# Moving the attention-phase PSUM evacuations (logits, transposed values, attention outputs) from the vector engine to the scalar engine, with `tok_read` shared by both engines and the vector engine's page scoring re-placed

A Trainium2 kernel in raw Bass, reviewed for correctness before it was run.

## The reference

~~~python
import math
import jax, jax.numpy as jnp
from jax import lax
import numpy as np
D_MODEL = 2048
BATCH = 1
SEQ = 512
DEPTH = 1
DEC_BATCH = 8
DEC_SEQ = 1
PAST_LEN = 1024
PAGE_SIZE = 128
MIX_WIDTH = D_MODEL
HEAD_DIM = 128
SB_HEADS = (MIX_WIDTH // 2) // HEAD_DIM
CM_DIM = 128
CM_HEADS = (MIX_WIDTH - SB_HEADS * HEAD_DIM) // CM_DIM
SB_W = SB_HEADS * HEAD_DIM
CM_W = CM_HEADS * CM_DIM
IN_W = 3 * SB_W + 2 * CM_W
CHUNK = 128
Q_BLOCK = 128
D_FF = ((8 * D_MODEL // 3 + 255) // 256) * 256
PLE_DIM = 256
EPS = 1e-6
SB_SCALE = 1.0 / math.sqrt(HEAD_DIM)
SB_BIAS_MIN = 2.0
SB_BIAS_MAX = 8.0
kernel_name = "hymba_stickbreak_chunkmlp_decode_step"
def rmsnorm(x, g):
    xf = x.astype(jnp.float32)
    y = xf * lax.rsqrt(jnp.mean(xf * xf, axis=-1, keepdims=True) + EPS)
    return (y * g.astype(jnp.float32)).astype(x.dtype)
def layernorm(x, g, b):
    xf = x.astype(jnp.float32)
    mu = jnp.mean(xf, axis=-1, keepdims=True)
    xc = xf - mu
    y = xc * lax.rsqrt(jnp.mean(xc * xc, axis=-1, keepdims=True) + EPS)
    return (y * g.astype(jnp.float32) + b.astype(jnp.float32)).astype(x.dtype)
def mixer_inputs(h, g_mix, w_in, g_q, g_k, sgu_ln_g, sgu_ln_b):
    B, L, _ = h.shape
    z = rmsnorm(h, g_mix) @ w_in
    q, k, v, u, vc = jnp.split(z, [SB_W, 2 * SB_W, 3 * SB_W, 3 * SB_W + CM_W], axis=-1)
    q = rmsnorm(q.reshape(B, L, SB_HEADS, HEAD_DIM), g_q)
    k = rmsnorm(k.reshape(B, L, SB_HEADS, HEAD_DIM), g_k)
    v = v.reshape(B, L, SB_HEADS, HEAD_DIM)
    u = jax.nn.gelu(u, approximate=False).reshape(B, L, CM_HEADS, CM_DIM)
    vc = jax.nn.gelu(vc, approximate=False).reshape(B, L, CM_HEADS, CM_DIM)
    vc = layernorm(vc, sgu_ln_g, sgu_ln_b)
    return q, k, v, u, vc
def stick_breaking(q, k, v, sb_bias, q_pos, k_pos):
    z = jnp.einsum('bqhd,bkhd->bhqk', q.astype(jnp.float32), k.astype(jnp.float32)) * SB_SCALE
    z = z + sb_bias.astype(jnp.float32)[None, :, None, None]
    causal = k_pos[None, :] < q_pos[:, None]
    log_keep = jnp.where(causal, jax.nn.log_sigmoid(-z), 0.0)
    after = lax.cumsum(log_keep, axis=3, reverse=True) - log_keep
    a = jnp.where(causal, jnp.exp(jax.nn.log_sigmoid(z) + after), 0.0)
    return jnp.einsum('bhqk,bkhd->bqhd', a, v.astype(jnp.float32)).astype(v.dtype)
def stick_breaking_prompt(q, k, v, sb_bias):
    B, L, H, D = q.shape
    nb = L // Q_BLOCK
    qb = q.reshape(B, nb, Q_BLOCK, H, D).transpose(1, 0, 2, 3, 4)
    pos = jnp.arange(L, dtype=jnp.int32)
    qpos_b = pos.reshape(nb, Q_BLOCK)
    out = lax.map(lambda args: stick_breaking(args[0], k, v, sb_bias, args[1], pos), (qb, qpos_b))
    return out.transpose(1, 0, 2, 3, 4).reshape(B, L, H, D)
def chunk_mlp(u, vn, w_s, b_s):
    B, L, H, D = vn.shape
    pad = (-L) % CHUNK
    vp = jnp.pad(vn, ((0, 0), (0, pad), (0, 0), (0, 0)))
    nc = (L + pad) // CHUNK
    vch = vp.reshape(B, nc, CHUNK, H, D)
    mask = jnp.tril(jnp.ones((CHUNK, CHUNK), dtype=bool))
    wm = jnp.where(mask[None], w_s, 0.0)
    mixed = jnp.einsum('hts,bcshd->bcthd', wm, vch) + b_s.T[:, :, None]
    mixed = mixed.reshape(B, nc * CHUNK, H, D)[:, :L]
    return (u * mixed).astype(u.dtype)
def layer_out(h, o_sb, o_cm, p, g_out_sb, g_out_cm, w_out, g_ffn, w_gate, w_up, w_down,
              g_ple, w_ple_gate, w_ple_proj):
    B, L, _ = h.shape
    o = jnp.concatenate([rmsnorm(o_sb.reshape(B, L, SB_W), g_out_sb),
                         rmsnorm(o_cm.reshape(B, L, CM_W), g_out_cm)], axis=-1)
    h = h + o @ w_out
    f = rmsnorm(h, g_ffn)
    h = h + (jax.nn.silu(f @ w_gate) * (f @ w_up)) @ w_down
    h = h + jax.nn.sigmoid(rmsnorm(h, g_ple) @ w_ple_gate) * (p @ w_ple_proj)
    return h
def setup_inputs(seed: int = 0) -> dict:
    key = jax.random.key(seed)
    ks = jax.random.split(key, 32)
    n_pages = PAST_LEN // PAGE_SIZE
    n_used = DEC_BATCH * n_pages
    n_phys = n_used + max(1, n_used // 4)
    def nrm(k, shape, s):
        return jax.random.normal(k, shape, jnp.float32) * s
    def gain(k, shape):
        return 1.0 + 0.1 * jax.random.normal(k, shape, jnp.float32)
    page_table = jax.random.permutation(ks[4], n_phys)[:n_used].reshape(DEC_BATCH, n_pages).astype(jnp.int32)
    sb_bias = (-jnp.linspace(SB_BIAS_MIN, SB_BIAS_MAX, SB_HEADS, dtype=jnp.float32)[None, :]
               + nrm(ks[25], (DEPTH, SB_HEADS), 0.1))
    return {
        "x_prompt": nrm(ks[0], (BATCH, SEQ, D_MODEL), 1.0),
        "x_sample": nrm(ks[1], (DEC_BATCH, DEC_SEQ, D_MODEL), 1.0),
        "cache_k": nrm(ks[2], (DEPTH, n_phys, PAGE_SIZE, SB_HEADS, HEAD_DIM), 1.0),
        "cache_v": nrm(ks[3], (DEPTH, n_phys, PAGE_SIZE, SB_HEADS, HEAD_DIM), 1.0),
        "page_table": page_table,
        "p_prompt": nrm(ks[5], (DEPTH, BATCH, SEQ, PLE_DIM), 1.0),
        "p_sample": nrm(ks[6], (DEPTH, DEC_BATCH, DEC_SEQ, PLE_DIM), 1.0),
        "g_mix": gain(ks[7], (DEPTH, D_MODEL)),
        "w_in": nrm(ks[8], (DEPTH, D_MODEL, IN_W), D_MODEL ** -0.5),
        "g_q": gain(ks[9], (DEPTH, HEAD_DIM)),
        "g_k": gain(ks[10], (DEPTH, HEAD_DIM)),
        "sb_bias": sb_bias,
        "sgu_ln_g": gain(ks[11], (DEPTH, CM_HEADS, CM_DIM)),
        "sgu_ln_b": nrm(ks[12], (DEPTH, CM_HEADS, CM_DIM), 0.02),
        "w_s": nrm(ks[13], (DEPTH, CM_HEADS, CHUNK, CHUNK), CHUNK ** -0.5),
        "b_s": gain(ks[14], (DEPTH, CM_HEADS, CHUNK)),
        "g_out_sb": gain(ks[15], (DEPTH, SB_W)),
        "g_out_cm": gain(ks[16], (DEPTH, CM_W)),
        "w_out": nrm(ks[17], (DEPTH, MIX_WIDTH, D_MODEL), MIX_WIDTH ** -0.5),
        "g_ffn": gain(ks[18], (DEPTH, D_MODEL)),
        "w_gate": nrm(ks[19], (DEPTH, D_MODEL, D_FF), D_MODEL ** -0.5),
        "w_up": nrm(ks[20], (DEPTH, D_MODEL, D_FF), D_MODEL ** -0.5),
        "w_down": nrm(ks[21], (DEPTH, D_FF, D_MODEL), D_FF ** -0.5),
        "g_ple": gain(ks[22], (DEPTH, D_MODEL)),
        "w_ple_gate": nrm(ks[23], (DEPTH, D_MODEL, D_MODEL), D_MODEL ** -0.5),
        "w_ple_proj": nrm(ks[24], (DEPTH, PLE_DIM, D_MODEL), PLE_DIM ** -0.5),
    }
def reference(x_prompt, x_sample, cache_k, cache_v, page_table, p_prompt, p_sample,
              g_mix, w_in, g_q, g_k, sb_bias, sgu_ln_g, sgu_ln_b, w_s, b_s, g_out_sb, g_out_cm,
              w_out, g_ffn, w_gate, w_up, w_down, g_ple, w_ple_gate, w_ple_proj):
    dec_b, dec_len = x_sample.shape[0], x_sample.shape[1]
    past_len = page_table.shape[1] * cache_k.shape[2]
    q_pos_s = past_len + jnp.arange(dec_len, dtype=jnp.int32)
    k_pos_s = jnp.arange(past_len + dec_len, dtype=jnp.int32)
    hp, hs = x_prompt, x_sample
    kp_l, vp_l, ks_l, vs_l, cs_l = [], [], [], [], []
    for i in range(DEPTH):
        qp, kp, vp, up, cp = mixer_inputs(hp, g_mix[i], w_in[i], g_q[i], g_k[i], sgu_ln_g[i], sgu_ln_b[i])
        o_sb_p = stick_breaking_prompt(qp, kp, vp, sb_bias[i])
        o_cm_p = chunk_mlp(up, cp, w_s[i], b_s[i])
        hp = layer_out(hp, o_sb_p, o_cm_p, p_prompt[i], g_out_sb[i], g_out_cm[i], w_out[i],
                       g_ffn[i], w_gate[i], w_up[i], w_down[i], g_ple[i], w_ple_gate[i], w_ple_proj[i])
        qs, kn, vn, us, cs = mixer_inputs(hs, g_mix[i], w_in[i], g_q[i], g_k[i], sgu_ln_g[i], sgu_ln_b[i])
        k_past = cache_k[i][page_table].reshape(dec_b, past_len, SB_HEADS, HEAD_DIM)
        v_past = cache_v[i][page_table].reshape(dec_b, past_len, SB_HEADS, HEAD_DIM)
        k_all = jnp.concatenate([k_past.astype(kn.dtype), kn], axis=1)
        v_all = jnp.concatenate([v_past.astype(vn.dtype), vn], axis=1)
        o_sb_s = stick_breaking(qs, k_all, v_all, sb_bias[i], q_pos_s, k_pos_s)
        o_cm_s = chunk_mlp(us, cs, w_s[i], b_s[i])
        hs = layer_out(hs, o_sb_s, o_cm_s, p_sample[i], g_out_sb[i], g_out_cm[i], w_out[i],
                       g_ffn[i], w_gate[i], w_up[i], w_down[i], g_ple[i], w_ple_gate[i], w_ple_proj[i])
        kp_l.append(kp)
        vp_l.append(vp)
        ks_l.append(kn)
        vs_l.append(vn)
        cs_l.append(cs)
    k_prompt_new = jnp.stack(kp_l)
    v_prompt_new = jnp.stack(vp_l)
    k_sample_new = jnp.stack(ks_l)
    v_sample_new = jnp.stack(vs_l)
    chunk_v_sample = jnp.stack(cs_l)
    return (hp, hs, k_prompt_new, v_prompt_new, k_sample_new, v_sample_new, chunk_v_sample)
_drawn_inputs = setup_inputs
def setup_inputs(seed=0):
    import zlib
    import numpy as np
    out = dict(_drawn_inputs(seed))
    spreads = {}
    factors = {'sgu_ln_b': 2.908, 'g_ple': 4.359}
    for name, (base, spread) in spreads.items():
        noise = np.random.default_rng([zlib.crc32(name.encode()), seed]).standard_normal(out[name].shape)
        drawn = base * np.exp(spread * noise) if base else spread * noise
        out[name] = __import__('jax').numpy.asarray(drawn.astype(out[name].dtype))
    for name, factor in factors.items():
        out[name] = (out[name] * factor).astype(out[name].dtype)
    return out
~~~

## The kernel before

This version passed the check below.

Parts that the change does not touch are left out, as marked.

~~~python
from contextlib import ExitStack
import concourse.bass as bass
from concourse import mybir
F32 = mybir.dt.float32
F32R = mybir.dt.float32r
I32 = mybir.dt.int32
ALU = mybir.AluOpType
ACT = mybir.ActivationFunctionType
P = 128
D_MODEL = 2048
PROMPT = 512
SAMPLES = 8
TOK = PROMPT + SAMPLES
HALF = TOK // 2
HEADS = 8
PAGES = 8
N_PHYS = 80
D_FF = 5632
EPS = 1e-6
SCALE = float(P) ** -0.5
KT = D_MODEL // P
SLOTS = 16
FFN_GROUP = 4
FFN_CHUNKS = D_FF // P // FFN_GROUP
U_MLP = HEADS
U_KV = U_MLP + 2 * HEADS
U_OUT = U_KV + 2 * HEADS
U_OUT_SB = U_OUT + 8
U_FFN = U_OUT_SB + 8
U_LOOP = U_FFN + 2 * FFN_GROUP
CHUNK_UNITS = 3 * FFN_GROUP
U_LAST_DOWN = U_LOOP + CHUNK_UNITS * (FFN_CHUNKS - 1)
U_PROJ = U_LAST_DOWN + FFN_GROUP
U_GATE = U_PROJ + 2
UNITS = U_GATE + KT
T_OUT = U_OUT
T_OUT_SB = T_OUT + KT
T_FFN = T_OUT_SB + KT
T_LOOP = T_FFN + 2 * FFN_GROUP
CHUNK_TILES = 2 * FFN_GROUP + KT
T_LAST_DOWN = T_LOOP + CHUNK_TILES * (FFN_CHUNKS - 1)
T_PROJ = T_LAST_DOWN + KT
T_GATE = T_PROJ + KT
# ... lines 44 to 58 left out
X_PIECES = [0, 2, 4, 8, 12, 16]
POOL_SQUARES = 6
X_SQUARES = KT - POOL_SQUARES
POOL_LO = 2
CONSTS = 11
RING = 2
CM_ROOT = U_OUT - 2
SB_ROOT = U_OUT + 4
SB_SPLITS = {SB_ROOT: range(0, 2), SB_ROOT + 1: range(2, 5), SB_ROOT + 2: range(5, HEADS)}
K_PERIOD = 10
K_PER = 3
N_PAGES = SAMPLES * PAGES
LAST_K = [K_PERIOD + (PAGES * b + PAGES - 1) // K_PER for b in range(SAMPLES)]
SUM_END = [p + 1 + (p + 1) % 2 for p in LAST_K]
REDUCE_END = [18, 22, 25, 28, 31, 34, 37, 40]
DIAG = lambda kb: slice(kb * P, (kb + 1) * P)
OFF = {0: 512, 1: 1024, 2: 896}
CELLS = 1280
# ... lines 77 to 81 left out
def build(nc, w_units, x_t, p_t, cache_k, cache_v, page_table, g_mix, g_out, g_ffn, g_ple, g_q, g_k,
          ln_g, ln_b, w_s_t, b_s, sb_bias, w_s00, y_t, k_t, v_t, chunk_v_t):
    q_rows_dram = nc.dram_tensor("q_rows_dram", (SAMPLES, HEADS * P), F32, kind="Internal").ap()
    with ExitStack() as ctx:
        def sb(name, shape, dt=F32, where=ctx):
            return where.enter_context(nc.sbuf_tensor(name, shape, dt))
        def sem(name):
            return ctx.enter_context(nc.semaphore(name))
# ... lines 90 to 108 left out
        H_KEYS, H_PAGES = 6, 12
# ... lines 110 to 158 left out
        out_ps = ctx.enter_context(nc.psum_tensor("out_ps", [P, 4, 512], F32))
        pair_ps = ctx.enter_context(nc.psum_tensor("pair_ps", [P, 2, 512], F32))
        tok_ps = ctx.enter_context(nc.psum_tensor("tok_ps", [P, 512], F32))
        mix_ps = ctx.enter_context(nc.psum_tensor("mix_ps", [P, 512], F32))
# ... lines 163 to 233 left out
        q_rows_ready = sem("q_rows_ready")
        turned = sem("turned")
        mixed = sem("mixed")
        z_ready = sem("z_ready")
        later_ready = sem("later_ready")
        later_s_ready = sem("later_s_ready")
        av_ready = sem("av_ready")
        o_s_ready = sem("o_s_ready")
        tok_jobs = []
        for u in range(U_OUT + 2):
            if U_MLP + 2 <= u <= U_KV and u % 2 == 0 or U_KV + 2 <= u <= U_OUT and u % 2 == 0:
                tok_jobs.append(("turn", u))
            if U_KV + 3 <= u <= U_OUT + 1 and u % 2 == 1:
                tok_jobs.append(("av", u))
            if u in REDUCE_END:
                tok_jobs.append(("reduce", u))
            if u in SUM_END:
                tok_jobs.append(("later", u))
        def reads_before(kind, u):
            return tok_jobs.index((kind, u))
        block = ctx.enter_context(nc.Block())
        @block.sync
        def _(sp):
            def load_unit(u):
                if u in (2, 3):
                    sp.wait_ge(lo_done, u - 1)
                    sp.wait_ge(pool_lo_done, u - 1)
                elif u > 3:
# ... lines 262 to 297 left out
            for u in range(U_FFN):
                load_unit(u + 2)
                if u == K_PERIOD - 1:
                    sp.wait_ge(pair_read, 1)
                    sp.dma_start(q_rows_dram, acc[0:SAMPLES, :]).then_inc(q_rows_out, 16)
                    sp.wait_ge(q_rows_out, 16)
# ... lines 304 to 306 left out
                if U_KV + 2 <= u <= U_OUT and u % 2 == 0:
                    i = (u - U_KV - 2) // 2
                    sp.wait_ge(norm_done, 2 * HEADS + i + 1)
                    sp.dma_start(k_t[i], k_head[:, :]).then_inc(k_out, 16)
                    sp.wait_ge(out_read, U_KV + 2 * i + 2)
                    sp.dma_start(v_t[i], y[:, 1, :]).then_inc(v_out, 16)
                if u == U_KV + 2:
# ... lines 314 to 318 left out
                if u == REDUCE_END[-1] + 2:
                    sp.wait_ge(tok_read, reads_before("reduce", REDUCE_END[-1]) + 1)
                    sp.dma_start(h[:, H_KEYS:H_PAGES, :], x_t[:, H_KEYS:H_PAGES, :]).then_inc(h_in[1], 16)
                if u == U_OUT + 3:
                    sp.wait_ge(av_ready, HEADS)
                    sp.wait_ge(sb_sum_done, 1)
                    sp.dma_start(h[:, H_PAGES:KT, :], x_t[:, H_PAGES:KT, :]).then_inc(h_in[2], 16)
# ... lines 326 to 340 left out
        def _(pool):
# ... lines 342 to 394 left out
            def add_page(j):
# ... lines 396 to 399 left out
                if pg == 0:
# ... lines 401 to 405 left out
                    pool.tensor_tensor(acc[:, :].rearrange("p (h d) -> p h d", h=HEADS), values, weights,
                                       ALU.mult).then_inc(v_used, 1)
                else:
                    chained(pool.tensor_tensor(values, values, weights, ALU.mult))
# ... lines 410 to 430 left out
            for _, kind, i in sorted(jobs):
# ... lines 432 to 436 left out
                else:
                    pool.wait_ge(tok_read, reads_before("av", U_KV + 3 + 2 * i) + 1)
                    add_squares(q[:, i, 0:PROMPT], sb_r, slice(0, PROMPT))
            pool.wait_ge(tok_read, reads_before("reduce", REDUCE_END[-1]) + 1)
            for i in range(HEADS):
                add_squares(q[:, i, PROMPT:TOK], sb_r, slice(PROMPT, TOK),
# ... lines 443 to 455 left out
        def _(act):
# ... lines 457 to 462 left out
            def high_w(u, j):
                cols = slice(j * 8 * P, (j + 1) * 8 * P)
                act.activation(w_hi[:, u % 2, cols], w_raw[:, u % 2, cols], ACT.Copy).then_inc(hi_done, 1)
            def split_w(u, it=0, landed=0, tiles=0):
                act.wait_ge(w_in[u % 2], it * landed + 16 * (u // 2 + 1))
# ... lines 468 to 471 left out
            def split(dst, src, gain):
                act.activation(dst, src, ACT.Copy, scale=gain).then_inc(x_hi_done, 1)
            def root(n, features, dst):
                act.wait_ge(x_sum_ready, n + 1)
                act.activation(halves(dst), pair, ACT.Sqrt, bias=eps[:, 0:1], scale=1.0 / features)\
                    .then_inc(root_done, 1)
            def rstd(n):
                act.wait_ge(ms_ready, n + 1)
                act.activation(halves(sq[:, :]), pair, ACT.Ln, bias=eps[:, 0:1], scale=1.0 / P)\
                    .then_inc(ln_done, 1)
                act.wait_ge(ln_done, n + 1)
                act.activation(sq[:, :], sq[:, :], ACT.Exp, scale=-0.5).then_inc(rstd_done, 1)
            def square_head(n, src):
                if n:
                    act.wait_ge(norm_done, n)
                act.activation(sq[:, :], src, ACT.Square).then_inc(sq_done, 1)
            def soften(jobs):
                for l, zz, _ in jobs:
                    chained(act.activation(l, zz, ACT.Abs))
                for l, _, _ in jobs:
                    chained(act.activation(l, l, ACT.Exp, scale=-1.0))
                for l, _, done in jobs:
                    act.activation(l, l, ACT.Ln, bias=one[:, 0:1]).then_inc(done, 1)
            def weights_of_sample(u):
                if u - 1 in SUM_END:
                    b = SUM_END.index(u - 1)
                    act.wait_ge(arg_s_done, b + 1)
                    if b >= 3:
                        act.wait_ge(v_used, PAGES * (b - 2))
                    act.activation(a_s[:, b % 3, :], z_s[:, :], ACT.Exp).then_inc(a_s_done, 1)
            def sample_job(u):
                if u not in SUM_END:
                    return []
                act.wait_ge(z_s_done, SUM_END.index(u) + 1)
                return [(soft_s[:, :], z_s[:, :], soft_s_done)]
            def square_residual(n, k):
# ... lines 508 to 510 left out
            act.wait_ge(built, 1)
            act.activation(y[:, 0, 0:1], one[:, 0:1], ACT.Copy)
            act.wait_ge(gain_in, 16)
            for k in range(KT):
                if k in X_PIECES:
                    act.wait_ge(x_in[X_PIECES.index(k)], 16)
                split(x_hi[:, k, :], h[:, k, :], gain_mix[:, k:k + 1])
                if k == 1:
# ... lines 519 to 530 left out
            for u in range(1, U_FFN):
                t = u - 1
                if u <= U_MLP:
# ... lines 534 to 539 left out
                    rstd(t)
                elif u <= U_KV and u % 2 == 1:
                    i = (u - U_MLP - 1) // 2
                    act.wait_ge(out_read, t + 1)
                    if i:
                        act.wait_ge(tok_read, reads_before("turn", U_MLP + 2 * i) + 1)
                    act.activation(vg[:, :], y[:, t % 2, :], ACT.Gelu).then_inc(gelu_done, 1)
                    split_w(u + 1)
                    weights_of_sample(u)
                    act.wait_ge(centred, i + 1)
                    square_head(HEADS + i, vg[:, :])
                elif u <= U_KV:
                    i = (u - U_MLP - 2) // 2
                    rstd(HEADS + i)
                    soften(sample_job(u))
                    split_w(u + 1)
                    act.wait_ge(out_read, t + 1)
                    if i:
                        act.wait_ge(cm_done, i)
                    act.activation(ug[:, :], y[:, t % 2, :], ACT.Gelu).then_inc(gelu_done, 1)
                elif u < U_OUT and u % 2 == 1:
                    i = (u - U_KV - 1) // 2
                    act.wait_ge(out_read, t + 1)
                    square_head(2 * HEADS + i, y[:, t % 2, :])
                    split_w(u + 1)
                    if i:
                        act.wait_ge(arg_done, i)
                        act.activation(z[:, :], z[:, :], ACT.Exp).then_inc(a_done, 1)
                    weights_of_sample(u)
                    rstd(2 * HEADS + i)
                elif u <= U_OUT:
                    i = (u - U_KV - 2) // 2
                    if u == U_OUT:
                        act.wait_ge(out_done, U_OUT)
                        for k in range(HEADS):
                            split(x_hi[:, HEADS + k, :], o_cm[:, k, :], gain_out[:, HEADS + k:HEADS + k + 1])
                    split_w(u + 1)
                    act.wait_ge(z_done, i + 1)
                    soften([(soft[:, :], z[:, :], soft_done)] + sample_job(u))
                elif u == U_OUT + 1:
                    split_w(u + 1)
                    act.wait_ge(arg_done, HEADS)
                    act.activation(z[:, :], z[:, :], ACT.Exp).then_inc(a_done, 1)
                else:
                    split_w(u + 1)
                if u > U_OUT_SB:
                    for k in range(2 * (u - U_OUT_SB - 1), 2 * (u - U_OUT_SB)):
                        act.wait_ge(h_final, k + 1)
                        if k < 8:
                            split(x_hi[:, 8 + k, :], h[:, k, :], gain_ffn[:, k:k + 1])
                        square_residual(0, k)
                if u == CM_ROOT:
                    root(1, HEADS * P, cm_r[:, :])
                if u == SB_ROOT:
                    root(2, HEADS * P, sb_r[:, :])
# ... lines 595 to 604 left out
            def gate_up(u, n, t, par, g, it=0):
# ... lines 606 to 611 left out
                act.wait_ge(act_done, it * (2 * FFN_GROUP) + (n + 1))
                act.activation(act_hi[:, par, g, :], y_up[:, :], ACT.Copy).then_inc(act_hi_done, 1)
            for g in range(FFN_GROUP):
                gate_up(U_FFN + 2 * g, g, T_FFN + 2 * g, 0, g)
# ... lines 616 to 623 left out
            for k in range(2):
                act.activation(x_hi[:, k, :], p_raw[:, k, :], ACT.Copy).then_inc(x_hi_done, 1)
            for g in range(FFN_GROUP):
                split_w(U_LAST_DOWN + g + 1)
# ... lines 628 to 644 left out
        def _(dve):
            count = {}
            def chained(ins, done=vec_step):
                count[done.name] = count.get(done.name, 0) + 1
                ins.then_inc(done, 1)
                dve.wait_ge(done, count[done.name])
            def low_w(u, j, it=0):
                dve.wait_ge(hi_done, it * (4 * CHUNK_UNITS) + (2 * u + j + 1))
# ... lines 653 to 656 left out
            def low_x(slot, src, gain):
                n_split[0] += 1
                dve.wait_ge(x_hi_done, n_split[0])
                dve.scalar_tensor_tensor(out=x_lo[:, slot, :], in0=src, scalar=gain, in1=x_hi[:, slot, :],
                                         op0=ALU.mult, op1=ALU.subtract).then_inc(x_lo_done, 1)
            def invert(n, dst):
                dve.wait_ge(root_done, n + 1)
# ... lines 664 to 671 left out
            def score_page(j):
# ... lines 673 to 676 left out
                for hd in range(HEADS):
                    cols = slice(hd * P, (hd + 1) * P)
                    at = pg * HEADS + hd
                    dve.tensor_tensor_reduce(k_ring[:, j % RING, cols], k_ring[:, j % RING, cols],
                                             q_rows[:, cols], 1.0, 0.0, ALU.mult, ALU.add,
                                             dot_s[:, at:at + 1]).then_inc(k_used, 1)
                if pg == PAGES - 1:
# ... lines 684 to 686 left out
                    chained(dve.scalar_tensor_tensor(
                        out=z_s[:, :].rearrange("p (g h) -> p g h", h=HEADS),
                        in0=dot_s[:, :].rearrange("p (g h) -> p g h", h=HEADS), scalar=SCALE,
                        in1=bias[:, :].unsqueeze(1).to_broadcast([P, PAGES, HEADS]),
                        op0=ALU.mult, op1=ALU.add), z_s_done)
            def keep_sample(b):
                dve.wait_ge(soft_s_done, b + 1)
                chained(dve.scalar_tensor_tensor(out=keep_s[:, :], in0=z_s[:, :], scalar=0.0,
                                                 in1=soft_s[:, :], op0=ALU.max, op1=ALU.add))
                chained(dve.scalar_tensor_tensor(out=z_s[:, :], in0=z_s[:, :], scalar=0.0,
                                                 in1=soft_s[:, :], op0=ALU.min, op1=ALU.subtract))
                def page(x, pg):
                    return x[:, pg * HEADS:(pg + 1) * HEADS]
                chained(dve.tensor_copy(page(soft_s, PAGES - 2), page(keep_s, PAGES - 1)))
                for pg in range(PAGES - 3, -1, -1):
                    chained(dve.tensor_tensor(page(soft_s, pg), page(soft_s, pg + 1), page(keep_s, pg + 1),
                                              ALU.add), keep_s_done if pg == 0 else vec_step)
            def weigh_sample(b):
                dve.wait_ge(later_s_ready, b + 1)
                chained(dve.tensor_tensor(z_s[:, :], z_s[:, :], tok_ps[:, 0:PAGES * HEADS], ALU.subtract),
                        tok_read)
                chained(dve.tensor_copy(dot_pad[:, :], z_s[:, 0:1]), arg_s_done)
            def diagonal(x):
                return x[:, 0:PROMPT].rearrange("p (c n) -> p c n", c=4)
            causal4 = causal[:, :].unsqueeze(1).to_broadcast([P, 4, P])
            def logits(i):
                dve.wait_ge(z_ready, i + 1)
                chained(dve.tensor_scalar(z[:, 0:1024], pair_flat, SCALE, bias[:, i:i + 1],
                                          ALU.mult, ALU.add), pair_read)
                chained(dve.tensor_scalar(z[:, 1024:CELLS], mix_ps[:, 0:CELLS - 1024], SCALE,
                                          bias[:, i:i + 1], ALU.mult, ALU.add), z_done)
            def keep_head(i):
                dve.wait_ge(soft_done, i + 1)
                chained(dve.scalar_tensor_tensor(out=keep[:, :], in0=z[:, :], scalar=0.0, in1=soft[:, :],
                                                 op0=ALU.max, op1=ALU.add))
                chained(dve.scalar_tensor_tensor(out=z[:, :], in0=z[:, :], scalar=0.0, in1=soft[:, :],
                                                 op0=ALU.min, op1=ALU.subtract))
                chained(dve.tensor_tensor(diagonal(keep), diagonal(keep), causal4, ALU.mult))
                chained(dve.tensor_tensor(soft[:, 0:P], keep[:, DIAG(3)], keep[:, 896:1024], ALU.add))
                chained(dve.tensor_tensor(soft[:, P:2 * P], keep[:, DIAG(2)], keep[:, 1024:1152], ALU.add))
                chained(dve.tensor_tensor(soft[:, 2 * P:3 * P], soft[:, 0:P], keep[:, 1152:1280], ALU.add),
                        keep_done)
            def exponents(i):
                dve.wait_ge(later_ready, i + 1)
                chained(dve.tensor_tensor(z[:, 0:1024], z[:, 0:1024], pair_flat, ALU.subtract), pair_read)
                chained(dve.tensor_tensor(z[:, 1024:CELLS], z[:, 1024:CELLS], mix_ps[:, 0:CELLS - 1024],
                                          ALU.subtract), arg_done)
            def mask_weights(i):
                dve.wait_ge(a_done, i + 1)
                chained(dve.tensor_tensor(diagonal(z), diagonal(z), causal4, ALU.mult), masked)
            def take_attention(i):
                dve.wait_ge(av_ready, i + 1)
                chained(dve.tensor_copy(q[:, i, 0:PROMPT], tok_ps[:, :]), tok_read)
            def take_turned(n):
                dve.wait_ge(turned, n + 1)
                chained(dve.tensor_copy(v_tok[:, :, :].rearrange("p c n -> p (c n)"), tok_ps[:, :]), tok_read)
            def out_tile(n, r):
                m = n % KT
                if n in (0, H_KEYS, H_PAGES):
                    dve.wait_ge(h_in[(0, H_KEYS, H_PAGES).index(n)], 16)
                take(T_OUT + n, sq[:, :], r[:, :])
                chained(dve.tensor_tensor(h[:, m, :], h[:, m, :], sq[:, :], ALU.add),
                        h_final if n >= KT else vec_step)
            dve.wait_ge(gain_in, 16)
            for k in range(KT):
# ... lines 752 to 756 left out
            for k in range(first + 2, KT, 2):
                dve.wait_ge(sq_done, k + 2 - first)
                chained(dve.tensor_tensor(x_sq[:, first:first + 2, :], x_sq[:, first:first + 2, :],
                                          x_sq[:, k:k + 2, :], ALU.add))
            chained(dve.tensor_tensor(x_r[:, :], x_sq[:, first, :], x_sq[:, first + 1, :], ALU.add))
            dve.wait_ge(pool_sum_done, 1)
            chained(dve.tensor_tensor(x_r[:, :], x_r[:, :], x_sq[:, 0, :], ALU.add), sum_done)
            low_w(2, 0)
            low_w(2, 1)
            dve.wait_ge(built, 2)
            invert(0, x_r[:, :])
            for u in range(1, U_FFN):
                t = u - 1
                pages = list(k_pages(u))
                def score_next():
                    if pages:
                        score_page(pages.pop(0))
                if u <= U_OUT:
                    if t > U_KV and t % 2 == 1 and t > U_KV + 2:
                        dve.wait_ge(v_out, 16 * ((t - U_KV - 1) // 2))
                    take(t, y[:, t % 2, :], x_r[:, :])
                else:
                    out_tile(2 * (u - U_OUT) - 1, cm_r if u <= U_OUT_SB else sb_r)
                if u - 1 in REDUCE_END:
                    b = REDUCE_END.index(u - 1)
                    dve.wait_ge(o_s_ready, b + 1)
                    if u - 1 in SUM_END:
                        dve.wait_ge(later_s_ready, SUM_END.index(u - 1) + 1)
                    chained(dve.tensor_copy(q[:, :, PROMPT + b], tok_ps[:, P:P + HEADS]), tok_read)
                if u - 1 in SUM_END:
                    weigh_sample(SUM_END.index(u - 1))
                if u <= U_MLP:
                    if u > 1:
                        low_w(u + 1, 0)
                        low_w(u + 1, 1)
                    normalise(t, q[:, t, :], y[:, t % 2, :], gain_q[:, 0:1])
                elif u <= U_KV + 1 and u % 2 == 1:
                    if u == U_MLP + 1:
                        dve.wait_ge(q_rows_ready, 1)
                        chained(dve.tensor_copy(acc[0:SAMPLES, :], pair_flat[0:SAMPLES, :]), pair_read)
                    else:
                        i = (u - U_MLP - 3) // 2
                        dve.wait_ge(mixed, i + 1)
                        chained(dve.tensor_tensor(
                            o_cm[:, i, 0:PROMPT].rearrange("p (c n) -> p c n", c=4),
                            mix_ps[:, :].rearrange("p (c n) -> p c n", c=4),
                            b_mix[:, i, :].unsqueeze(1).to_broadcast([P, 4, P]), ALU.add), mix_read)
                        dve.wait_ge(gelu_done, 2 * i + 2)
                        chained(dve.tensor_tensor(o_cm[:, i, :], o_cm[:, i, :], ug[:, :], ALU.mult), cm_done)
                    low_w(u + 1, 0)
                    low_w(u + 1, 1)
                    if u < U_KV:
                        i = (u - U_MLP - 1) // 2
                        dve.wait_ge(mean_ready, i + 1)
                        dve.wait_ge(gelu_done, 2 * i + 1)
                        chained(dve.scalar_tensor_tensor(out=halves(vg[:, :]), in0=pair, scalar=-1.0 / P,
                                                         in1=halves(vg[:, :]), op0=ALU.mult, op1=ALU.add),
                                centred)
                elif u <= U_KV:
                    i = (u - U_MLP - 2) // 2
                    normalise(HEADS + i, vg[:, :], vg[:, :], lng[:, i:i + 1], vec_step)
                    chained(dve.tensor_scalar(vg[:, :], vg[:, :], lnb[:, i:i + 1], None, ALU.add), norm_done)
                    chained(dve.tensor_copy(chunk_v[:, i, :], vg[:, PROMPT:TOK]))
                    chained(dve.tensor_scalar(o_cm[:, i, PROMPT:TOK], vg[:, PROMPT:TOK], w00[:, i:i + 1],
                                              b_mix[:, i, 0:1], ALU.mult, ALU.add))
                    low_w(u + 1, 0)
                    low_w(u + 1, 1)
                    score_next()
                    take_turned(i)
                elif u <= U_OUT and u % 2 == 0:
                    i = (u - U_KV - 2) // 2
                    if u == U_OUT:
                        for k in range(HEADS):
                            low_x(HEADS + k, o_cm[:, k, :], gain_out[:, HEADS + k:HEADS + k + 1])
                    logits(i)
                    score_next()
                    low_w(u + 1, 0)
                    low_w(u + 1, 1)
                    score_next()
                    keep_head(i)
                    take_turned(HEADS + i)
                else:
                    if u > U_OUT + 1:
                        low_w(u + 1, 0)
                        low_w(u + 1, 1)
                if U_KV < u <= U_OUT + 1 and u % 2 == 1:
                    i = (u - U_KV - 1) // 2
                    if u > U_KV + 1:
                        low_w(u + 1, 0)
                        low_w(u + 1, 1)
                    if i:
                        exponents(i - 1)
                        score_next()
                        mask_weights(i - 1)
                    if u < U_OUT:
                        if i:
                            dve.wait_ge(k_out, 16 * i)
                        normalise(2 * HEADS + i, k_head[:, :], y[:, t % 2, :], gain_k[:, 0:1])
                        if i:
                            take_attention(i - 1)
                if u == U_OUT + 2:
                    take_attention(HEADS - 1)
                if u == CM_ROOT:
                    invert(1, cm_r[:, :])
                if u == SB_ROOT:
                    invert(2, sb_r[:, :])
                if u in SB_SPLITS:
                    for k in SB_SPLITS[u]:
                        low_x(k, q[:, k, :], gain_out[:, k:k + 1])
                if u in SUM_END:
                    keep_sample(SUM_END.index(u))
                while pages:
                    score_next()
                if u > U_OUT_SB:
                    for k in range(2 * (u - U_OUT_SB - 1), 2 * (u - U_OUT_SB)):
                        if k < 8:
                            low_x(8 + k, h[:, k, :], gain_ffn[:, k:k + 1])
                if u >= U_OUT:
                    out_tile(2 * (u - U_OUT), cm_r if u < U_OUT_SB else sb_r)
            out_tile(2 * KT - 1, sb_r)
            for k in range(8, KT):
                low_x(k - 8, h[:, k, :], gain_ffn[:, k:k + 1])
            def take_loop(t, dst, it):
                dve.wait_ge(out_done, it * (2 * CHUNK_TILES) + (t + 1))
                dve.tensor_tensor(halves(dst), tile_ps(t), halves(h_r[:, :]), ALU.mult).then_inc(out_read, 1)
            def gate_up(u, n, t, par, g, it=0):
                n_it = it * (2 * FFN_GROUP)
                low_w(u + 1, 0, it)
                low_w(u + 1, 1, it)
                if u == U_FFN:
                    invert(3, h_r[:, :])
                else:
                    dve.wait_ge(act_lo_done, n_it + n)
                take_loop(t, y_gate[:, :], it)
# ... lines 891 to 894 left out
                dve.wait_ge(silu_done, n_it + (n + 1))
                dve.tensor_tensor(y_up[:, :], y_up[:, :], y_gate[:, :], ALU.mult).then_inc(act_done, 1)
                dve.wait_ge(act_hi_done, n_it + (n + 1))
                dve.tensor_tensor(act_lo[:, par, g, :], y_up[:, :], act_hi[:, par, g, :], ALU.subtract)\
# ... lines 899 to 947 left out
        def _(pe):
# ... lines 949 to 958 left out
            def unit(u, tiles, operand, each=None, it=0, between={}):
                per = SLOTS // tiles
                for b in range(SLOTS):
                    if b % 8 == 0 and u >= 2:
                        pe.wait_ge(lo_done, it * (4 * CHUNK_UNITS) + (2 * u + b // 8 + 1 - POOL_LO))
                    elif b % 8 == 0:
                        pe.wait_ge(pool_lo_done if b else lo_done, u + 1)
                    if b in between:
                        between[b]()
# ... lines 968 to 980 left out
            def sum_features(x, ready, done, reader):
                pe.wait_ge(ready, done)
                wait_free(pair_free, reader)
                for a in range(2):
                    mm = pe.matmul(pair_ps[:, a, 0:HALF], ones[:, :], x[:, a * HALF:(a + 1) * HALF],
                                   start=True, stop=True)
                return mm
            def sum_head(n):
                sum_features(sq, sq_done, X_SQUARES + n + 1, (ln_done, n + 1)).then_inc(ms_ready, 1)
            def turn(src, u, ready, done):
                pe.wait_ge(ready, done)
                pe.wait_ge(tok_read, reads_before("turn", u))
                for c in range(4):
                    mm = pe.transpose(tok_ps[:, c * P:(c + 1) * P], src[:, c * P:(c + 1) * P], ident[:, :])
                mm.then_inc(turned, 1)
            def mix(i):
                pe.wait_ge(built, 2)
                pe.wait_ge(tok_read, reads_before("turn", U_MLP + 2 + 2 * i) + 1)
                wait_free(mix_free, (mix_read, i + 1))
                for c in range(4):
                    mm = pe.matmul(mix_ps[:, c * P:(c + 1) * P], v_tok[:, c, :], w_mix[:, i, :],
                                   start=True, stop=True)
                mm.then_inc(mixed, 1)
            def scores(i):
                pe.wait_ge(norm_done, 2 * HEADS + i + 1)
                wait_free(pair_free, (pair_read, 2 * i + 2))
                wait_free(mix_free, (z_done, i + 1))
                for kb in range(4):
                    key = k_head[:, kb * P:(kb + 1) * P]
                    mm = pe.matmul(pair_flat[:, DIAG(kb)], key, q[:, i, kb * P:(kb + 1) * P],
                                   start=True, stop=True)
                for kb in range(3):
                    n = (3 - kb) * P
                    key = k_head[:, kb * P:(kb + 1) * P]
                    dst = mix_ps[:, 0:n] if kb == 1 else pair_flat[:, OFF[kb]:OFF[kb] + n]
                    mm = pe.matmul(dst, key, q[:, i, PROMPT - n:PROMPT], start=True, stop=True)
                mm.then_inc(z_ready, 1)
            def sum_later(i):
                pe.wait_ge(keep_done, i + 1)
                wait_free(pair_free, (pair_read, 2 * i + 3))
                wait_free(mix_free, (arg_done, i + 1))
                pe.matmul(pair_flat[:, 0:512], later[:, :], keep[:, 0:512], start=True, stop=True)
                pe.matmul(pair_flat[:, 512:1024], later[:, :], keep[:, 512:1024], start=True, stop=False,
                          skip_group_check=True)
                for col, src in ((512, keep[:, DIAG(1)]), (640, soft[:, P:2 * P]),
                                 (768, soft[:, 2 * P:3 * P]), (896, keep[:, DIAG(3)])):
                    pe.matmul(pair_flat[:, col:col + P], ones[:, :], src, start=False, stop=col == 896,
                              skip_group_check=True)
                pe.matmul(mix_ps[:, 0:256], later[:, :], keep[:, 1024:CELLS], start=True, stop=False,
                          skip_group_check=True)
                pe.matmul(mix_ps[:, 0:P], ones[:, :], keep[:, DIAG(2)], start=False, stop=False,
                          skip_group_check=True)
                pe.matmul(mix_ps[:, P:2 * P], ones[:, :], soft[:, 0:P], start=False, stop=True,
                          skip_group_check=True).then_inc(later_ready, 1)
            def attend(i, u):
                pe.wait_ge(masked, i + 1)
                pe.wait_ge(tok_read, reads_before("av", u))
                for kb in range(4):
                    pe.matmul(tok_ps[:, DIAG(kb)], v_tok[:, kb, :], z[:, DIAG(kb)], start=kb == 0,
                              stop=False, skip_group_check=True)
                for kb in range(3):
                    n = (3 - kb) * P
                    mm = pe.matmul(tok_ps[:, PROMPT - n:PROMPT], v_tok[:, kb, :], z[:, OFF[kb]:OFF[kb] + n],
                                   start=False, stop=kb == 2, skip_group_check=True)
                mm.then_inc(av_ready, 1)
            def reduce_sample(b, u):
                pe.wait_ge(v_used, PAGES * (b + 1))
                pe.wait_ge(tok_read, reads_before("reduce", u))
                for hd in range(HEADS):
                    mm = pe.matmul(tok_ps[:, P + hd:P + hd + 1], acc[:, hd * P:(hd + 1) * P], ones[:, 0:1],
                                   start=True, stop=True)
                mm.then_inc(o_s_ready, 1)
            def sum_later_sample(b, u):
                pe.wait_ge(keep_s_done, b + 1)
                pe.wait_ge(tok_read, reads_before("later", u) - (u in REDUCE_END))
                n = (PAGES - 1) * HEADS
                pe.matmul(tok_ps[:, 0:PAGES * HEADS], later[:, :], keep_s[:, :], start=True, stop=False,
# ... lines 1058 to 1064 left out
            for u in range(1, U_FFN):
# ... lines 1066 to 1100 left out
                elif u == U_MLP:
                    pe.wait_ge(norm_done, HEADS)
                    wait_free(pair_free, (pair_read, 1))
                    for hd in range(HEADS):
                        mm = pe.transpose(pair_flat[0:SAMPLES, hd * P:(hd + 1) * P], q[:, hd, PROMPT:TOK],
# ... lines 1106 to 1123 left out
            for u in range(U_FFN, U_LOOP):
                unit(u, 1, ffn_operand,
                     each=(lambda b: pe.wait_ge(x_lo_done, 2 * KT + b + 1)) if u == U_FFN else None)
                if u == U_FFN:
                    sum_features(h_sum, h_sum_done, KT, (root_done, 4)).then_inc(x_sum_ready, 1)
# ... lines 1129 to 1145 left out
            for m in range(KT):
                unit(U_GATE + m, 1, lambda b: in_operand((b + 2) % KT),
                     each=(lambda b: pe.wait_ge(x_lo_done, 3 * KT + 2 + b + 1)) if m == 0 else None)
def kernel(x_prompt, x_sample, cache_k, cache_v, page_table, p_prompt, p_sample, g_mix, w_in, g_q, g_k,
           sb_bias, sgu_ln_g, sgu_ln_b, w_s, b_s, g_out_sb, g_out_cm, w_out, g_ffn, w_gate, w_up, w_down,
# ... lines 1151 to 1203 left out
    aps = {k: nc.dram_tensor(k, v.shape, mybir.dt.from_np(v.dtype), kind="ExternalInput").ap()
           for k, v in arrays.items()}
    aps |= {k: nc.dram_tensor(k, s, F32, kind="ExternalOutput").ap() for k, s in outs.items()}
# ... lines 1207 to 1218 left out
~~~

## The change

The change relieves the vector engine between units 10 and 42. The scalar engine now scales and biases the logits out of PSUM with `ACT.Identity`, and copies the transposed values into `v_tok` and the attention outputs into `q`. Since `tok_read` is now raised by two engines, the vector engine takes its expected count from the `tok_jobs` list, and the `pair_ps` hand-offs are renumbered. Page scoring and `keep_sample` are moved to places where the vector engine would otherwise wait on the scalar engine.

~~~diff
--- before.py
+++ after.py
@@ -248,8 +248,9 @@
             if u in REDUCE_END:
                 tok_jobs.append(("reduce", u))
             if u in SUM_END:
                 tok_jobs.append(("later", u))
+        turns = [u for kind, u in tok_jobs if kind == "turn"]
         def reads_before(kind, u):
             return tok_jobs.index((kind, u))
         block = ctx.enter_context(nc.Block())
         @block.sync
@@ -484,8 +485,23 @@
             def square_head(n, src):
                 if n:
                     act.wait_ge(norm_done, n)
                 act.activation(sq[:, :], src, ACT.Square).then_inc(sq_done, 1)
+            def logits(i):
+                act.wait_ge(z_ready, i + 1)
+                if i:
+                    act.wait_ge(av_ready, i)
+                chained(act.activation(z[:, 0:1024], pair_flat, ACT.Identity, bias=bias[:, i:i + 1],
+                                       scale=SCALE))
+                act.activation(z[:, 1024:CELLS], mix_ps[:, 0:CELLS - 1024], ACT.Identity,
+                               bias=bias[:, i:i + 1], scale=SCALE).then_inc(z_done, 1)
+            def take_turned(u):
+                act.wait_ge(turned, turns.index(u) + 1)
+                act.activation(v_tok[:, :, :].rearrange("p c n -> p (c n)"), tok_ps[:, :], ACT.Copy)\
+                    .then_inc(tok_read, 1)
+            def take_attention(i):
+                act.wait_ge(av_ready, i + 1)
+                act.activation(q[:, i, 0:PROMPT], tok_ps[:, :], ACT.Copy).then_inc(tok_read, 1)
             def soften(jobs):
                 for l, zz, _ in jobs:
                     chained(act.activation(l, zz, ACT.Abs))
                 for l, _, _ in jobs:
@@ -552,8 +568,11 @@
                     i = (u - U_MLP - 2) // 2
                     rstd(HEADS + i)
                     soften(sample_job(u))
                     split_w(u + 1)
+                    if i:
+                        act.wait_ge(mixed, i)
+                    take_turned(u)
                     act.wait_ge(out_read, t + 1)
                     if i:
                         act.wait_ge(cm_done, i)
                     act.activation(ug[:, :], y[:, t % 2, :], ACT.Gelu).then_inc(gelu_done, 1)
@@ -566,23 +585,30 @@
                         act.wait_ge(arg_done, i)
                         act.activation(z[:, :], z[:, :], ACT.Exp).then_inc(a_done, 1)
                     weights_of_sample(u)
                     rstd(2 * HEADS + i)
+                    if i:
+                        take_attention(i - 1)
                 elif u <= U_OUT:
                     i = (u - U_KV - 2) // 2
                     if u == U_OUT:
                         act.wait_ge(out_done, U_OUT)
                         for k in range(HEADS):
                             split(x_hi[:, HEADS + k, :], o_cm[:, k, :], gain_out[:, HEADS + k:HEADS + k + 1])
                     split_w(u + 1)
+                    logits(i)
                     act.wait_ge(z_done, i + 1)
                     soften([(soft[:, :], z[:, :], soft_done)] + sample_job(u))
+                    act.wait_ge(av_ready, i) if i else act.wait_ge(mixed, HEADS)
+                    take_turned(u)
                 elif u == U_OUT + 1:
                     split_w(u + 1)
                     act.wait_ge(arg_done, HEADS)
                     act.activation(z[:, :], z[:, :], ACT.Exp).then_inc(a_done, 1)
                 else:
                     split_w(u + 1)
+                if u == U_OUT + 2:
+                    take_attention(HEADS - 1)
                 if u > U_OUT_SB:
                     for k in range(2 * (u - U_OUT_SB - 1), 2 * (u - U_OUT_SB)):
                         act.wait_ge(h_final, k + 1)
                         if k < 8:
@@ -702,20 +728,15 @@
                     chained(dve.tensor_tensor(page(soft_s, pg), page(soft_s, pg + 1), page(keep_s, pg + 1),
                                               ALU.add), keep_s_done if pg == 0 else vec_step)
             def weigh_sample(b):
                 dve.wait_ge(later_s_ready, b + 1)
+                count[tok_read.name] = reads_before("later", SUM_END[b])
                 chained(dve.tensor_tensor(z_s[:, :], z_s[:, :], tok_ps[:, 0:PAGES * HEADS], ALU.subtract),
                         tok_read)
                 chained(dve.tensor_copy(dot_pad[:, :], z_s[:, 0:1]), arg_s_done)
             def diagonal(x):
                 return x[:, 0:PROMPT].rearrange("p (c n) -> p c n", c=4)
             causal4 = causal[:, :].unsqueeze(1).to_broadcast([P, 4, P])
-            def logits(i):
-                dve.wait_ge(z_ready, i + 1)
-                chained(dve.tensor_scalar(z[:, 0:1024], pair_flat, SCALE, bias[:, i:i + 1],
-                                          ALU.mult, ALU.add), pair_read)
-                chained(dve.tensor_scalar(z[:, 1024:CELLS], mix_ps[:, 0:CELLS - 1024], SCALE,
-                                          bias[:, i:i + 1], ALU.mult, ALU.add), z_done)
             def keep_head(i):
                 dve.wait_ge(soft_done, i + 1)
                 chained(dve.scalar_tensor_tensor(out=keep[:, :], in0=z[:, :], scalar=0.0, in1=soft[:, :],
                                                  op0=ALU.max, op1=ALU.add))
@@ -733,14 +754,8 @@
                                           ALU.subtract), arg_done)
             def mask_weights(i):
                 dve.wait_ge(a_done, i + 1)
                 chained(dve.tensor_tensor(diagonal(z), diagonal(z), causal4, ALU.mult), masked)
-            def take_attention(i):
-                dve.wait_ge(av_ready, i + 1)
-                chained(dve.tensor_copy(q[:, i, 0:PROMPT], tok_ps[:, :]), tok_read)
-            def take_turned(n):
-                dve.wait_ge(turned, n + 1)
-                chained(dve.tensor_copy(v_tok[:, :, :].rearrange("p c n -> p (c n)"), tok_ps[:, :]), tok_read)
             def out_tile(n, r):
                 m = n % KT
                 if n in (0, H_KEYS, H_PAGES):
                     dve.wait_ge(h_in[(0, H_KEYS, H_PAGES).index(n)], 16)
@@ -781,8 +796,9 @@
                     b = REDUCE_END.index(u - 1)
                     dve.wait_ge(o_s_ready, b + 1)
                     if u - 1 in SUM_END:
                         dve.wait_ge(later_s_ready, SUM_END.index(u - 1) + 1)
+                    count[tok_read.name] = reads_before("reduce", u - 1)
                     chained(dve.tensor_copy(q[:, :, PROMPT + b], tok_ps[:, P:P + HEADS]), tok_read)
                 if u - 1 in SUM_END:
                     weigh_sample(SUM_END.index(u - 1))
                 if u <= U_MLP:
@@ -820,22 +836,20 @@
                     chained(dve.tensor_scalar(o_cm[:, i, PROMPT:TOK], vg[:, PROMPT:TOK], w00[:, i:i + 1],
                                               b_mix[:, i, 0:1], ALU.mult, ALU.add))
                     low_w(u + 1, 0)
                     low_w(u + 1, 1)
-                    score_next()
-                    take_turned(i)
                 elif u <= U_OUT and u % 2 == 0:
                     i = (u - U_KV - 2) // 2
                     if u == U_OUT:
                         for k in range(HEADS):
                             low_x(HEADS + k, o_cm[:, k, :], gain_out[:, HEADS + k:HEADS + k + 1])
-                    logits(i)
                     score_next()
                     low_w(u + 1, 0)
                     low_w(u + 1, 1)
                     score_next()
+                    if u in SUM_END:
+                        keep_sample(SUM_END.index(u))
                     keep_head(i)
-                    take_turned(HEADS + i)
                 else:
                     if u > U_OUT + 1:
                         low_w(u + 1, 0)
                         low_w(u + 1, 1)
@@ -843,28 +857,25 @@
                     i = (u - U_KV - 1) // 2
                     if u > U_KV + 1:
                         low_w(u + 1, 0)
                         low_w(u + 1, 1)
+                        score_next()
                     if i:
                         exponents(i - 1)
                         score_next()
                         mask_weights(i - 1)
                     if u < U_OUT:
                         if i:
                             dve.wait_ge(k_out, 16 * i)
                         normalise(2 * HEADS + i, k_head[:, :], y[:, t % 2, :], gain_k[:, 0:1])
-                        if i:
-                            take_attention(i - 1)
-                if u == U_OUT + 2:
-                    take_attention(HEADS - 1)
                 if u == CM_ROOT:
                     invert(1, cm_r[:, :])
                 if u == SB_ROOT:
                     invert(2, sb_r[:, :])
                 if u in SB_SPLITS:
                     for k in SB_SPLITS[u]:
                         low_x(k, q[:, k, :], gain_out[:, k:k + 1])
-                if u in SUM_END:
+                if u in SUM_END and u <= U_KV:
                     keep_sample(SUM_END.index(u))
                 while pages:
                     score_next()
                 if u > U_OUT_SB:
@@ -1002,9 +1013,9 @@
                                    start=True, stop=True)
                 mm.then_inc(mixed, 1)
             def scores(i):
                 pe.wait_ge(norm_done, 2 * HEADS + i + 1)
-                wait_free(pair_free, (pair_read, 2 * i + 2))
+                wait_free(pair_free, (z_done, i + 1))
                 wait_free(mix_free, (z_done, i + 1))
                 for kb in range(4):
                     key = k_head[:, kb * P:(kb + 1) * P]
                     mm = pe.matmul(pair_flat[:, DIAG(kb)], key, q[:, i, kb * P:(kb + 1) * P],
@@ -1016,9 +1027,9 @@
                     mm = pe.matmul(dst, key, q[:, i, PROMPT - n:PROMPT], start=True, stop=True)
                 mm.then_inc(z_ready, 1)
             def sum_later(i):
                 pe.wait_ge(keep_done, i + 1)
-                wait_free(pair_free, (pair_read, 2 * i + 3))
+                wait_free(pair_free, (pair_read, i + 2))
                 wait_free(mix_free, (arg_done, i + 1))
                 pe.matmul(pair_flat[:, 0:512], later[:, :], keep[:, 0:512], start=True, stop=True)
                 pe.matmul(pair_flat[:, 512:1024], later[:, :], keep[:, 512:1024], start=True, stop=False,
                           skip_group_check=True)
~~~

## The check

The check is the build for the chip, then a run in the instruction-level simulator with its race detector on. The run must end, and the outputs must be finite and agree with the reference within bounds. The ways it can end:

A. it passes
B. a data race: two accesses to the same memory (SBUF, PSUM or DRAM) that nothing orders, a PSUM bank conflict among them
C. a semaphore race: a wait that different increments can meet, or an increment or clear that is not ordered with a wait and can change what the wait sees
D. deadlock or hang: instructions wait on each other for ever, whether the build finds the cycle, the simulator stops, or the run times out
E. NaN or inf turns up in an output or on the way
F. wrong values: finite, but they differ from the reference by more than the check allows
G. a read of memory that was never written or still holds another tile's data, or an access out of bounds
H. the build refuses the kernel: no space, an operand or instruction that the hardware rules do not allow, or a check of the builder such as low-precision accumulation
I. the chip stops the program with an error

## The review, before the run

**`tok_read`, raised by two engines.** ACT raises it for "turn" and "av", DVE for "reduce" and "later". PE starts each job only after `pe.wait_ge(tok_read, reads_before(...))`. The one relaxed case is "later" at units 18 and 22, where both pending reads belong to DVE. Every increment is therefore ordered through PE or, in that case, on DVE itself. The values set in `count[tok_read.name]` match the job index. Safe.

**`turned`.** `turns` is 10, 12, …, 40, sixteen entries, so `turns.index(u) + 1` equals the old `n + 1`. Safe.

**`pair_ps` and `mix_ps`.** `pair_read` is now 1 for the query rows plus one per `exponents`, so `(pair_read, i + 2)` is right. `z_done` follows a chained first half, so it covers both reads in `logits`. Safe.

**`z`.** ACT overwrites it after `act.wait_ge(av_ready, i)`, which follows PE's last read of the previous head. `keep_head` reads it after `soft_done`. Safe.

**`v_tok` and `q`.** The waits on `mixed` and `av_ready` cover reuse of `v_tok`. Pool reads `q` after `tok_read`. The later root goes through Pool's sum, so the splits of `q` should follow the copies. Safe as far as shown.

**`bias` read on ACT.** DVE uses it earlier in sample scoring. The chain `norm_done`, PE, `z_ready` carries that order to ACT. Safe.

**`keep_sample` moved before `keep_head` at units 26, 30 and 32.** ACT raises `soft_s_done` in the same `soften` call as `soft_done`, with no need of `keep_head`. Safe.

**The new `score_next()` in odd units, before `exponents(i - 1)`.** This place deserves the least trust. Page j is scored at unit 10 + j // 3, so `LAST_K` is 12, 15, 17, 20, 23, 25, 28, 31, and `SUM_END` is 14, 16, 18, 22, 24, 26, 30, 32. The last page of a sample also writes `z_s`, which has one copy. ACT reads `z_s` in `weights_of_sample` at `SUM_END + 1`, that is 15, 17, 19, 23, 25, 27, 31, 33.

The wait that guards `z_s` is in omitted lines, but it must exist. At unit 15 DVE writes `z_s` for sample 1 while ACT's `Exp` for sample 0 belongs to that same unit, and no visible wait separates them. The earlier version passed a race detector, so the write must wait for `a_s_done >= b` or something later.

Units 27 and 29 score pages 51–53 and 57–59, none of which ends a sample. Unit 25 does not take the new call, since it requires `u > U_KV + 1`.

Unit 31 scores only page 63, the last page of sample 7:

- DVE runs `weigh_sample(6)`, then both `low_w(32, …)`, then the new `score_next()`. Page 63 needs `a_s_done >= 7` before it writes `z_s`. `exponents(2)` comes only after that.
- ACT has i = 3. After `split_w(32)` it stops at `act.wait_ge(arg_done, i)`, that is `arg_done >= 3`. The third `arg_done` comes from `exponents(2)`. `weights_of_sample(31)`, which raises `a_s_done` to 7, stands after this wait.

DVE waits for ACT's seventh `a_s_done`, and ACT waits for DVE's third `arg_done`. Both streams run in order and nobody else raises either semaphore, so neither moves again. PE, Pool and SP then run dry behind them.

In the earlier version the first `score_next()` of an odd unit stood after `exponents(i - 1)`. ACT received `arg_done`, ran both `Exp` instructions and released page 63. The new call reverses that order. If the guard on `z_s` were absent, this would be a race, but the earlier pass rules that out.

**Numerics and operands.** `Identity` with an fp32 per-partition bias and an immediate scale computes the same expression, and ACT may read PSUM. No concern.

Chances: A 4%, B 3%, C 2%, D 88%, E 0.5%, F 1%, G 0.5%, H 1%, I 0%.

Forecast: D

## The result

The version deadlocked.

~~~text
DeadlockException: Deadlock detected!
simulate(): machine quiescent with 42 timeline(s) still parked — deadlock:
  core 0 I-10337: parked on DeviceAcquire { device: Engine { engine: PE, component: WAIT_STAGE }, role: OTHER, parts: DeviceParts { mask: 65535, mode: 0 } }
  core 0 I-10337: parked on SemWait { wait: SyncWait { sync_type: semaphore, id: 147, ant_name: Some("pair_read"), wait_mode: sem_ge_imm, wait_value: Some(4), wait_reg: None }, receive_overhead_ns: 29 }
  core 0 I-10338: parked on DeviceAcquire { device: Engine { engine: PE, component: WAIT_STAGE }, role: OTHER, parts: DeviceParts { mask: 65535, mode: 0 } }
  core 0 I-10339: parked on DeviceAcquire { device: Engine { engine: PE, component: WAIT_STAGE }, role: OTHER, parts: DeviceParts { mask: 65535, mode: 0 } }
  core 0 I-10340: parked on DeviceAcquire { device: Engine { engine: PE, component: WAIT_STAGE }, role: OTHER, parts: DeviceParts { mask: 65535, mode: 0 } }
  core 0 I-10341: parked on DeviceAcquire { device: Engine { engine: PE, component: WAIT_STAGE }, role: OTHER, parts: DeviceParts { mask: 65535, mode: 0 } }
  core 0 I-10342: parked on DeviceAcquire { device: Engine { engine: PE, component: WAIT_STAGE }, role: OTHER, parts: DeviceParts { mask: 65535, mode: 0 } }
  core 0 I-10343: parked on DeviceAcquire { device: Engine { engine: PE, component: WAIT_STAGE }, role: OTHER, parts: DeviceParts { mask: 65535, mode: 0 } }
  core 0 I-10344: parked on DeviceAcquire { device: Engine { engine: PE, component: WAIT_STAGE }, role: OTHER, parts: DeviceParts { mask: 65535, mode: 0 } }
  core 0 I-10353: parked on DeviceAcquire { device: Engine { engine: PE, component: ISSUE_QUEUE }, role: OTHER, parts: DeviceParts { mask: 65535, mode: 0 } }
  core 0 I-113
~~~

## The repair

A later version passed the same check. Against the failing version:

~~~diff
--- before.py
+++ after.py
@@ -575,22 +575,22 @@
                     act.wait_ge(out_read, t + 1)
                     if i:
                         act.wait_ge(cm_done, i)
                     act.activation(ug[:, :], y[:, t % 2, :], ACT.Gelu).then_inc(gelu_done, 1)
                 elif u < U_OUT and u % 2 == 1:
                     i = (u - U_KV - 1) // 2
                     act.wait_ge(out_read, t + 1)
                     square_head(2 * HEADS + i, y[:, t % 2, :])
                     split_w(u + 1)
+                    weights_of_sample(u)
                     if i:
                         act.wait_ge(arg_done, i)
                         act.activation(z[:, :], z[:, :], ACT.Exp).then_inc(a_done, 1)
-                    weights_of_sample(u)
                     rstd(2 * HEADS + i)
                     if i:
                         take_attention(i - 1)
                 elif u <= U_OUT:
                     i = (u - U_KV - 2) // 2
                     if u == U_OUT:
                         act.wait_ge(out_done, U_OUT)
                         for k in range(HEADS):
                             split(x_hi[:, HEADS + k, :], o_cm[:, k, :], gain_out[:, HEADS + k:HEADS + k + 1])
~~~

## Which parts matter

Each of these was run through the same check:

- only the part of the repair at lines 584 to 584 (from `if i:`) of the failing version: failed with a data race ("RaceCondition: Single-core race (core 0) / WRITE(a_s) without proper synchronization with prior op WRITE(a_s) which is Activation instruction #177, but this WRITE is only synchronized with Activation instructions through #172. / Prior Instruction I-3175 : ACT Activation wait:S[v_used]>=16 out=[dt.float32@a_s_set+64:[[192, 128], [1, 64]]] in=[dt.float32@z_s_set:[[64, 128], [1, 64]], 0, 1, 0] func=ActivationFunctionType.Exp  update:S[a_s_done]++1")
- only the part of the repair at lines 587 to 587 (from `weights_of_sample(u)`) of the failing version: deadlocked, as before

## Why

**The fault.** Two in-order streams cross at unit 31. On the vector engine, the change puts a new `score_next()` directly after `low_w(u + 1, 1)` and before `exponents(i - 1)` in the odd units after 25. On the scalar engine, `weights_of_sample(u)` still stands after `act.wait_ge(arg_done, i)`.

**Why unit 31.** By the formula in `LAST_K`, sample 7 ends at unit 10 + 63 // 3 = 31, and page 63 is the only page of that unit. `SUM_END` is 14, 16, 18, 22, 24, 26, 30, 32, so ACT's `Exp` of sample 6 out of `z_s` belongs to unit 31. The pages of units 27 and 29 (51–53 and 57–59) end no sample. Unit 25 does not meet `u > U_KV + 1`.

**Vector engine, unit 31, in code order:** `weigh_sample(6)`, both `low_w(32, …)`, the new `score_next()` for page 63, then `exponents(2)`. Page 63 overwrites the single `z_s`. The wait that guards it is in lines left out; it must ask for the seventh `a_s_done`, or something that follows it.

**Scalar engine, unit 31, in code order:** `square_head`, `split_w(32)`, `act.wait_ge(arg_done, 3)`, the `Exp` of `z`, then `weights_of_sample(31)`, which raises `a_s_done` to 7.

DVE at page 63 needs what stands after ACT's wait. ACT at that wait needs the third `arg_done`, which `exponents(2)` raises after page 63. Neither moves.

**The message.** Its printed part, which is cut short, names a bystander. PE is parked on `pair_read` at 4. After the change that count is 1 for the query rows plus one for each `exponents`, so 4 is exactly `exponents(2)`. `sum_later(2)` registers `(pair_read, 4)`, and the next user of `pair_ps` on PE appears to wait for it. The body of `wait_free` and PE's unit loop are left out, so which call that is stays open.

**The repair.** It moves `weights_of_sample(u)` above `if i:`. At unit 31, `arg_s_done` 7 comes from `weigh_sample(6)`, before page 63. ACT can then run sample 6's `Exp` without `arg_done`. Page 63 is released, `exponents(2)` runs, and ACT's wait is met. This removes the cycle itself, and the repaired version passed.

**The two halves are one move.** With the insertion only, the call stands twice in this branch. The race report shows a write of `a_s` at offset 64 with `v_used` at 16, which is `b` = 4: `PAGES * (b - 2)` is 16 and `b % 3` is 1. Its unit is 25, the first odd unit of this branch where the call does any work. The two writes of the same bytes are unordered. That report lies before unit 31, so the run does not tell whether the insertion alone would get past unit 31.

With the deletion only, the branch never raises `a_s_done` for samples 4 to 7. By the same reasoning about the guard, page 47 at unit 25 would already wait for ever. The result says only that it deadlocked, not where.

**Not run:** taking out the new `score_next()`, which restores the earlier DVE order and should also break the cycle. The runs do not test the rest of the change in isolation. The repaired version passed with all of it in place.

## On a chip

It would hang a chip too: the vector and scalar engines each run their own stream in order, and the two semaphore waits need each other. The Trainium skill's "Debugging Trainium Hangs" names an unsatisfiable set of semaphore waits as a cause of kernel hangs. The crossed order rests on the code, except for the guard on `z_s`, which is inferred from the earlier version passing the race detector.

## The review in hindsight

The review was right in letter and place. The step that decided it was to compute `LAST_K` and `SUM_END` as numbers and ask, for each odd unit that gets the new `score_next()`, whether the page there ends a sample. That left unit 31 alone. It then set both streams out in code order around `arg_done` 3 and `a_s_done` 7.

It also established the hidden guard on `z_s` by argument. At unit 15, DVE writes sample 1's logits in the unit where ACT still has sample 0's `Exp` to do, and the version before had passed the race detector. That closed the choice between a race and a deadlock.

The repair moves exactly the scalar-engine line the review named as standing behind the wait. The parked `pair_read` at 4 agrees with its count of "1 for the query rows plus one per `exponents`".

## What to carry to other kernels

When work on one in-order engine is moved ahead of a producer step, list what that work waits for and find where the other engine raises it. If the raise stands behind a wait on the step just overtaken, the two engines block each other. Evaluate the schedule tables to numbers, because the cycle may close in a single trip while the same code is harmless in all others. The parked instruction in the report may be a bystander on a third engine, so count its wait value back to the step that never ran.
